# A change to a kernel

A Trainium2 kernel in raw Bass. Each change is traced through the code before it is run; then its result is given, and at the end why.

## The inputs

From the reference program:

~~~python
D_MODEL = 1024
BATCH = 1
SEQ = 1024
DEPTH = 1
DEC_BATCH = 8
DEC_SEQ = 8
PAST_LEN = 256
PAGE_SIZE = 128
HEAD_DIM = 64
N_HEADS = D_MODEL // HEAD_DIM
H_A = (3 * N_HEADS) // 8
G_B = N_HEADS // 4
H_C = N_HEADS - H_A - G_B
W_A = H_A * HEAD_DIM
W_B = G_B * HEAD_DIM
W_C = H_C * HEAD_DIM
MIX_WIDTH = W_A + W_B + W_C
GDN_CONV = 4
GDN_CHUNK = 64
CHUNK = 128
FOX_QBLOCK = 128
D_FF = 2816
FFN_CONV = 3
N_IN = 4 * W_A + 2 * H_A + 2 * W_B + 3 * W_C + H_C
EPS = 1e-6
NEG_INF = -1e30
kernel_name = 'hymba_gdn_gmlp_fox_convffn_step'
~~~

The reference program's inputs, by name, type and shape:

~~~text
x_prompt: float32 [1, 1024, 1024]
x_sample: float32 [8, 8, 1024]
state_gdn_conv: float32 [1, 8, 3, 1152]
state_gdn_S: float32 [1, 8, 6, 64, 64]
cache_fox_k: float32 [1, 20, 128, 6, 64]
cache_fox_v: float32 [1, 20, 128, 6, 64]
cache_fox_logf: float32 [1, 20, 128, 6]
state_ffn_conv: float32 [1, 8, 2, 5632]
page_table: int32 [8, 2]
c_prompt: float32 [1, 1024]
c_sample: float32 [8, 1024]
w_ada: float32 [1, 1024, 6144]
b_ada: float32 [1, 6144]
g_pre_mix: float32 [1, 1024]
g_post_mix: float32 [1, 1024]
g_pre_ffn: float32 [1, 1024]
g_post_ffn: float32 [1, 1024]
w_in: float32 [1, 1024, 3218]
w_out: float32 [1, 1024, 1024]
gdn_conv_w: float32 [1, 4, 1152]
gdn_A_log: float32 [1, 6]
gdn_dt_bias: float32 [1, 6]
gdn_norm_g: float32 [1, 64]
chunk_ln_g: float32 [1, 256]
chunk_ln_b: float32 [1, 256]
chunk_w_s: float32 [1, 4, 128, 128]
chunk_b_s: float32 [1, 4, 128]
fox_f_bias: float32 [1, 6]
w_up: float32 [1, 1024, 5632]
ffn_conv_w: float32 [1, 3, 5632]
w_down: float32 [1, 2816, 1024]
~~~

## The kernel

This version passes the check below. Parts that the changes do not touch are left out, as marked.

~~~python
import math
from contextlib import ExitStack
import concourse.bass as bass
import numpy as np
from concourse import mybir
F32 = mybir.dt.float32
BF16 = mybir.dt.bfloat16
F32R = mybir.dt.float32r
I32 = mybir.dt.int32
ACT = mybir.ActivationFunctionType
ALU = mybir.AluOpType
AX = mybir.AxisListType
P = 128
D = 1024
KD = D // P
# ... lines 16 to 30 left out
KF = D_FF // P
# ... lines 32 to 135 left out
    def __init__(self, eng, sem, base=0):
        self.eng, self.sem, self.base, self.n = eng, sem, base, 0
    def link(self, ins, K=None):
# ... lines 139 to 147 left out
    for sem, n in waits:
# ... lines 149 to 151 left out
        eng.wait_ge(sem, n)
def stage_semaphores(nc, own):
    taken = []
    def clear():
        nc.clear_and_free_semaphores(taken)
        nc.all_engine_barrier()
    own.callback(clear)
    def sem(name, ahead=0):
        taken.append(nc.alloc_semaphore(name=name))
        if ahead:
            nc.sync.sem_inc(taken[-1], ahead)
        return taken[-1]
    return sem
def flat(ap):
    return ap.rearrange("p a n -> p (a n)")
class Kernel:
    pass
def gain_shift(dve, K, n, psx, out, rows):
    if rows == P:
        for k in range(KD):
            last = dve.tensor_scalar(out[:, k, 0:P], psx[:, k, :], K.gain[:, n, k, 0:1], K.shift[:, n, k, 0:1],
                                     ALU.mult, ALU.add)
        return [last]
    steps = []
    for k in range(0, KD, 4):
        o = out[:, k:k + 4, 0:NSAMP].rearrange("p k (b s) -> p k b s", s=SSEQ)
        x = psx[:, k:k + 4, 0:NSAMP].rearrange("p k (b s) -> p k b s", s=SSEQ)
        for kk in range(4):
            g = K.gain[:, n, k + kk, 1:NSEQ].unsqueeze(2).broadcast_to([P, NBATCH, SSEQ])
            steps.append((o[:, kk], x[:, kk], g, ALU.mult))
    for k in range(KD):
        o = out[:, k, 0:NSAMP].rearrange("p (b s) -> p b s", s=SSEQ)
        s = K.shift[:, n, k, 1:NSEQ].unsqueeze(2).broadcast_to([P, NBATCH, SSEQ])
        steps.append((o, o, s, ALU.add))
    return steps
def token_projection(nc, ctx, K):
    with ExitStack() as own:
        sem = stage_semaphores(nc, own)
        sb = lambda n, s, d=F32: own.enter_context(nc.sbuf_tensor(n, s, d))
        NTT = NT + 1
        ROWS = [P] * NT + [NSAMP]
        STEPS = 3 * NTT
        FIRST = 4
        LATE = {2 + 3 * n: FIRST + n for n in range(NGRP - FIRST)}
        TURNED = (0, 1, 2, 3, 6, 7, 8, 9)
        LAST_TURNED = {g: sum(x < g for x in TURNED) for g in range(NGRP)}
        HALVES = 3
        wa = sb("wa", [P, HALVES, 4, 512])
        bT = sb("mod_bT", [P, 6 * KD])
        br = sb("mod_br", [NSEQ, 2, 512])
        cT = sb("cT", [P, KD, NSEQ])
        cs = sb("cs", [P, KD, 32])
        part = sb("mod_part", [P, 2, 512])
        mr = sb("mod_row", [NSEQ, 2, 512])
        modT = sb("modT", [P, 6 * KD, NSEQ])
        raw = K.w_raw
        wA = sb("tp_wA", [P, 2, KD, 512], F32R)
        wB = sb("tp_wB", [P, 2, KD, 384], F32R)
        xt = sb("tp_xt", [P, 2, D])
        junk = sb("tp_junk", [P, D], BF16)
        hs = sb("tp_hs", [P, KD, P])
        uv = sb("tp_uv", [P, 2, 2 * W_B])
        gb = sb("tp_gate", [P, 2, W_A])
        ob = sb("tp_ob", [P, 2, W_B])
        vs = sb("tp_vs", [P, 2, W_C])
        ss = sb("tp_ss", [P, 2, 4])
        mhalf = sb("tp_mhalf", [P, 1])
        st = sb("tp_st", [P, 6])
        mv = sb("tp_mv", [P, 4])
        gn = sb("tp_gn", [P, HD])
        lng = sb("tp_lng", [P, W_B])
        lnb = sb("tp_lnb", [P, W_B])
        wsT = sb("tp_wsT", [P, G_B, P])
        wsT8 = sb("tp_wsT8", [NSAMP, G_B, NSAMP])
        bs = sb("tp_bs", [P, 2, G_B])
        psX = own.enter_context(nc.psum_tensor("tp_psX", [P, KD, P], F32))
        psZ = [own.enter_context(nc.psum_tensor(f"tp_psZ{i}", [P, 512], F32)) for i in range(2)]
        psM = own.enter_context(nc.psum_tensor("tp_psM", [P, 512], F32))
        psP = own.enter_context(nc.psum_tensor("tp_psP", [P, 512], F32))
        psC = own.enter_context(nc.psum_tensor("tp_psC", [P, 512], F32))
# ... lines 232 to 239 stand in the diff
        ln_chain, ln_var, ln_v, ln_r, vln_set, mix_mm, ob_chain, ob_set, gate_set, half_set, ws_set, cv_out = (
            sem("tp_" + n) for n in "ln_chain ln_var ln_v ln_r vln_set mix_mm ob_chain ob_set gate_set half_set ws_set cv_out".split())
        block = own.enter_context(nc.Block())
        def cols(t):
            return slice(t * P, t * P + ROWS[t])
        def weights(s):
            return (wA, wB, wA)[s][:, :, :, 0:TM_PARTS[s][1]]
        @block.sync
        def _(sp):
            def x_load(t):
                after(sp, x_turned, t - 1)
                sp.dma_start(xt[0:ROWS[t], t % 2], K.x[cols(t)]).then_inc(x_in[t % 2], 16)
            def wa_load(g):
                if g not in TURNED:
                    after(sp, comb_out, g - 1)
                    sp.dma_start(br[:, g % 2], K.b_ada[g:g + 1].broadcast_to([NSEQ, 512])).then_inc(br_in[g % 2], 16)
                for half in range(2):
                    x = 2 * g + half
                    after(sp, mod_mm, x - HALVES + 1)
                    sp.dma_start(wa[:, x % HALVES], K.w_ada[g, :, 4 * half:4 * half + 4]).then_inc(wa_in[x % HALVES], 16)
            def raw_load(r):
                s, i = r // 4, r % 4
                c0, n = TM_PARTS[s]
                if r >= 2:
                    sp.wait_ge(wlo_d, min(4, r - 1))
                    after(sp, wlo_p, r - 5)
                sp.dma_start(raw[:, r % 2, :, 0:n], K.w_tm_d[:, 2 * i:2 * i + 2, c0:c0 + n]).then_inc(raw_in[r % 2], 16)
            def v_store(t):
                sp.wait_ge(z_out, 2 * NTT + t + 1)
                sp.dma_start(K.v_out[cols(t)], vs[0:ROWS[t], t % 2]).then_inc(v_out[t % 2], 16)
                sp.dma_start(K.scr_v[cols(t)], vs[0:ROWS[t], t % 2]).then_inc(v_out[t % 2], 16)
            sp.dma_start(cT[:], K.cT).then_inc(c_in, 16)
            wa_load(0)
# ... lines 273 to 279 stand in the diff
            raw_load(0)
            raw_load(1)
            x_load(2)
            for dst, src in ((gn[:], K.gn_d.broadcast_to([P, HD])), (lng[:], K.lng_d.broadcast_to([P, W_B])),
                             (lnb[:], K.lnb_d.broadcast_to([P, W_B])), (wsT[:], K.wsT_d), (wsT8[:], K.wsT8_d),
                             (bs[:], K.bs_d)):
# ... lines 286 to 297 stand in the diff
                if s == 1 and t in (0, 1, 2, 3):
                    raw_load(8 + t)
                if k in LATE:
                    g = LATE[k]
                    if g + 1 < NGRP:
                        wa_load(g + 1)
                if k - 2 in LATE and LATE[k - 2] not in TURNED:
                    g = LATE[k - 2]
                    sp.wait_ge(comb_out, g + 1)
                    sp.dma_start(K.scr[:, g * 512:(g + 1) * 512], mr[:, g % 2]).then_inc(scr_out[g % 2], 16)
                u = k - 3
                if 0 <= u < NTT:
                    sp.wait_ge(ob_set, u + 1)
                    sp.dma_start(K.scr_tok[cols(u), W_A:W_A + W_B], ob[0:ROWS[u], u % 2]).then_inc(ob_out[u % 2], 16)
                if k == STEPS - 4:
                    sp.wait_ge(wlo_d, 4)
                    sp.wait_ge(wlo_p, 7)
                    sp.dma_start(flat(raw[:, 0]), K.w_fm_d[0].rearrange("p k n -> p (k n)")).then_inc(K.w_fm_in, 16)
                if u == NT:
                    sp.dma_start(K.chunk_v, uv[0:NSAMP, NT % 2, W_B:2 * W_B]).then_inc(cv_out, 16)
                u = k - 1 - NTT
                if 0 <= u < NTT:
                    sp.wait_ge(gate_set, u + 1)
                    sp.dma_start(K.scr_tok[cols(u), 0:W_A], gb[0:ROWS[u], u % 2]).then_inc(gate_out[u % 2], 16)
                if k - 1 >= 2 * NTT:
                    v_store(k - 1 - 2 * NTT)
            v_store(NT)
            sp.wait_ge(cv_out, 16)
            for k in range(2):
                n = (NT + 2 - k) // 2
                sp.wait_ge(ob_out[k], 16 * n)
                sp.wait_ge(gate_out[k], 16 * n)
                sp.wait_ge(v_out[k], 32 * n)
                sp.wait_ge(scr_out[k], 32)
        @block.gpsimd
        def _(pool):
            pool.memset(mhalf[:], -0.5).then_inc(half_set, 1)
            pool.memset(cs[:], 0.0).then_inc(cs_clear, 1)
            pool.wait_ge(half_set, 1)
            def norm(t):
                n = ROWS[t]
                pool.wait_ge(sumsq, t + 1)
                pool.tensor_scalar(ss[0:n, t % 2, 1:2], ss[0:n, t % 2, 0:1], 1.0 / D, EPS, ALU.mult, ALU.add).then_inc(ms_set, 1)
                pool.wait_ge(ms_set, t + 1)
                pool.tensor_tensor(ss[0:n, t % 2, 2:3], ss[0:n, t % 2, 1:2], mhalf[0:n], ALU.pow).then_inc(r_set, 1)
            def tril():
                pool.wait_ge(small_in, 96)
                pool.wait_ge(K.cst_in, 32)
                pool.tensor_tensor(wsT[:], wsT[:], K.tri.unsqueeze(1).broadcast_to([P, G_B, P]), ALU.mult).then_inc(ws_set, 1)
                pool.tensor_tensor(wsT8[:], wsT8[:], K.tri8.unsqueeze(1).broadcast_to([NSAMP, G_B, NSAMP]), ALU.mult)\
                    .then_inc(ws_set, 1)
            def lo(t):
                pool.wait_ge(hi_set, t + 1)
                pool.tensor_tensor(K.h_lo[:, :, cols(t)], hs[:, :, 0:ROWS[t]], K.h_hi[:, :, cols(t)], ALU.subtract).then_inc(lo_set, 1)
            def spread(t):
                n = ROWS[t]
                pool.wait_ge(ln_var, t + 1)
                pool.tensor_scalar(mv[0:n, 2:3], mv[0:n, 1:2], EPS, None, ALU.add).then_inc(ln_v, 1)
                pool.wait_ge(ln_v, t + 1)
                pool.tensor_tensor(mv[0:n, 3:4], mv[0:n, 2:3], mhalf[0:n], ALU.pow).then_inc(ln_r, 1)
            def split(r):
                s, i = r // 4, r % 4
                n = TM_PARTS[s][1]
                pool.wait_ge(whi_set, r + 1)
                pool.tensor_tensor(weights(s)[:, 1, 2 * i:2 * i + 2], raw[:, r % 2, :, 0:n], weights(s)[:, 0, 2 * i:2 * i + 2],
                                   ALU.subtract).then_inc(wlo_p, 1)
            norm(0)
            norm(1)
# ... lines 366 to 380 stand in the diff
        def _(pe):
            def turn(t):
                n = ROWS[t]
                pe.wait_ge(xn_set, t + 1)
                after(pe, h_set, t)
                for kk in range(KD):
                    last = pe.transpose(psX[:, kk, 0:n], xt[0:n, t % 2, kk * P:(kk + 1) * P], K.ident[0:n, 0:n])
                last.then_inc(x_turned, 1)
            def project(g):
                for half in range(2):
                    x = 2 * g + half
                    pe.wait_ge(wa_in[x % HALVES], 16 * (x // HALVES + 1))
                    if half == 0:
                        after(pe, part_set, g)
                    for q in range(4):
                        last = pe.matmul(psP[32 * q:32 * q + 32, :], cs[:, 4 * half + q, :], wa[:, x % HALVES, q, :], start=(half == 0),
                                         stop=(half == 1))
                    last.then_inc(mod_mm, 1)
            def combine(g):
                pe.wait_ge(part_set, g + 1)
                after(pe, comb_out, g)
                pick = K.cst[:, C_SEL9:C_SEL9 + NSEQ]
                if g in TURNED:
                    for c in range(4):
                        last = pe.matmul(psC[:, c * NSEQ:(c + 1) * NSEQ], part[:, g % 2, c * P:(c + 1) * P], pick, start=True, stop=True)
                else:
                    last = pe.matmul(psC[0:NSEQ, :], pick, part[:, g % 2, :], start=True, stop=True)
                last.then_inc(comb_mm, 1)
            def gemm(k):
                s, t = k // NTT, k % NTT
                n, w = TM_PARTS[s][1], weights(s)
                if s == 0:
# ... lines 413 to 418 stand in the diff
                        else:
                            pe.wait_ge(wlo_p, 4 * (s - 1) + kk // 2 + 1)
                    for m, (h, x) in enumerate(((K.h_hi, 0), (K.h_hi, 1), (K.h_lo, 0))):
                        last = pe.matmul(psZ[k % 2][0:ROWS[t], 0:n], h[:, kk, cols(t)], w[:, x, kk, :],
                                         start=(kk == 0 and m == 0), stop=(kk == KD - 1 and m == 2))
                last.then_inc(z_mm, 1)
            def mix(t):
                n = ROWS[t]
                if t == 0:
                    pe.wait_ge(ws_set, 2)
                pe.wait_ge(vln_set, t + 1)
                after(pe, ob_set, t)
                for g in range(G_B):
                    w = wsT[:, g, :] if n == P else wsT8[:, g, :]
                    last = pe.matmul(psM[0:n, g * HD:(g + 1) * HD], w, uv[0:n, t % 2, W_B + g * HD:W_B + (g + 1) * HD],
                                     start=True, stop=True)
                last.then_inc(mix_mm, 1)
            pe.wait_ge(c_silu, 1)
            project(0)
            pe.wait_ge(K.cst_in, 32)
            turn(0)
            for g in range(1, FIRST):
                project(g)
                combine(g - 1)
            combine(FIRST - 1)
            turn(1)
            for k in range(STEPS):
# ... lines 446 to 453 stand in the diff
                    project(LATE[k])
                if k - 1 in LATE:
# ... lines 456 to 462 stand in the diff
                n = ROWS[t]
                act.wait_ge(x_in[t % 2], 16 * (t // 2 + 1))
                act.activation(junk[0:n], xt[0:n, t % 2], ACT.Square, accum_out=ss[0:n, t % 2, 0:1]).then_inc(sumsq, 1)
                act.wait_ge(r_set, t + 1)
                act.activation(xt[0:n, t % 2], xt[0:n, t % 2], ACT.Copy, scale=ss[0:n, t % 2, 2:3]).then_inc(xn_set, 1)
            def collect(g):
                act.wait_ge(mod_mm, 2 * g + 2)
                after(act, comb_mm, g - 1)
                act.activation(part[:, g % 2], psP[:], ACT.Copy).then_inc(part_set, 1)
            def split(r):
                s, i = r // 4, r % 4
                n = TM_PARTS[s][1]
                act.wait_ge(raw_in[r % 2], 16 * (r // 2 + 1))
                if s == 2:
                    act.wait_ge(z_mm, NTT)
                act.activation(weights(s)[:, 0, 2 * i:2 * i + 2], raw[:, r % 2, :, 0:n], ACT.Copy).then_inc(whi_set, 1)
            def hi(t):
                act.wait_ge(h_set, t + 1)
                act.activation(K.h_hi[:, :, cols(t)], hs[:, :, 0:ROWS[t]], ACT.Copy).then_inc(hi_set, 1)
            def result(k):
                s, t = k // NTT, k % NTT
                n, z = ROWS[t], psZ[k % 2][0:ROWS[t], 0:TM_PARTS[s][1]]
                act.wait_ge(z_mm, k + 1)
                if s == 0:
                    after(act, ob_set, t - 1)
                    act.activation(uv[0:n, t % 2], z, ACT.Gelu_apprx_tanh).then_inc(z_out, 1)
                elif s == 1:
                    after(act, gate_out[t % 2], 16 * (t // 2))
                    act.activation(gb[0:n, t % 2], z, ACT.Silu).then_inc(z_out, 1)
                else:
                    after(act, v_out[t % 2], 32 * (t // 2))
                    act.activation(vs[0:n, t % 2], z, ACT.Copy).then_inc(z_out, 1)
            norm(0)
            norm(1)
            for g in range(FIRST):
                collect(g)
            split(0)
            split(1)
            hi(0)
            norm(2)
# ... lines 503 to 516 stand in the diff
        @block.vector
        def _(dve):
            ln = Chain(dve, ln_chain)
            oc = Chain(dve, ob_chain)
            def take(g):
                dve.wait_ge(comb_mm, g + 1)
                if g in TURNED:
                    dve.tensor_tensor(modT[:, 4 * g:4 * g + 4, :], psC[:, 0:4 * NSEQ].rearrange("p (c n) -> p c n", c=4),
                                      bT[:, 4 * g:4 * g + 4].unsqueeze(2).broadcast_to([P, 4, NSEQ]), ALU.add).then_inc(comb_out, 1)
                else:
                    if g >= 10:
                        dve.wait_ge(scr_out[g % 2], 16)
                    dve.wait_ge(br_in[g % 2], 16 * (1 if g < 10 else 2))
                    dve.tensor_tensor(mr[:, g % 2], psC[0:NSEQ, :], br[:, g % 2], ALU.add).then_inc(comb_out, 1)
            def split(r):
                s, i = r // 4, r % 4
                n = TM_PARTS[s][1]
                dve.wait_ge(whi_set, r + 1)
                dve.tensor_tensor(weights(s)[:, 1, 2 * i:2 * i + 2], raw[:, r % 2, :, 0:n], weights(s)[:, 0, 2 * i:2 * i + 2],
                                  ALU.subtract).then_inc(wlo_d, 1)
            def gains(n):
                shift, scale = ((0, 1), (3, 4))[n]
                dve.wait_ge(comb_out, (4, 10)[n])
                dve.wait_ge(K.cst_in, 32)
                dve.scalar_tensor_tensor(K.gain[:, n], modT[:, scale * KD:(scale + 1) * KD, :], 1.0,
                                         K.gpre[:, n, :].unsqueeze(2).broadcast_to([P, KD, NSEQ]), ALU.add, ALU.mult).then_inc(g_done, 1)
                dve.tensor_copy(K.shift[:, n], modT[:, shift * KD:(shift + 1) * KD, :]).then_inc(g_done, 1)
                dve.wait_ge(g_done, 2 * n + 2)
            def h(t):
                dve.wait_ge(x_turned, t + 1)
                after(dve, lo_set, t)
                made = gain_shift(dve, K, 0, psX, hs, ROWS[t])
                if t < NT:
                    made[0].then_inc(h_set, 1)
                else:
                    chain = Chain(dve, h_chain)
                    for n, (o, a, b, op) in enumerate(made):
                        ins = dve.tensor_tensor(o, a, b, op)
                        if n == len(made) // 2 - 1:
                            chain.link(ins)
                    ins.then_inc(h_set, 1)
            def moments(t):
                n = ROWS[t]
                dve.wait_ge(z_out, t + 1)
                ln.link(dve.bn_stats(st[0:n], uv[0:n, t % 2, W_B:2 * W_B]))
                dve.bn_aggr(mv[0:n, 0:2], st[0:n]).then_inc(ln_var, 1)
            def layernorm(t):
                n = ROWS[t]
                v = uv[0:n, t % 2, W_B:2 * W_B]
                dve.wait_ge(ln_r, t + 1)
                if t == 0:
                    dve.wait_ge(small_in, 96)
                ln.link(dve.tensor_scalar(v, v, mv[0:n, 0:1], mv[0:n, 3:4], ALU.subtract, ALU.mult))
                ln.link(dve.tensor_tensor(v, v, lng[0:n], ALU.mult))
                dve.tensor_tensor(v, v, lnb[0:n], ALU.add).then_inc(vln_set, 1)
            def gated(t):
                n = ROWS[t]
                o = ob[0:n, t % 2]
                b = bs[0:n, 0 if n == P else 1, :].unsqueeze(2).broadcast_to([n, G_B, HD])
                after(dve, ob_out[t % 2], 16 * (t // 2))
                dve.wait_ge(mix_mm, t + 1)
                oc.link(dve.tensor_tensor(o.rearrange("p (g d) -> p g d", g=G_B),
                                          psM[0:n, 0:W_B].rearrange("p (g d) -> p g d", g=G_B), b, ALU.add))
                dve.tensor_tensor(o, o, uv[0:n, t % 2, 0:W_B], ALU.mult).then_inc(ob_set, 1)
            def gate(t):
                n = ROWS[t]
# ... lines 583 to 588 stand in the diff
            gains(0)
            h(0)
            split(0)
            split(1)
            h(1)
            split(2)
            split(3)
            for k in range(STEPS):
                if 1 <= k <= NTT:
                    moments(k - 1)
                if k + 2 < NTT:
                    h(k + 2)
                if 1 <= k <= NTT:
                    layernorm(k - 1)
                if 2 <= k <= NTT + 1:
                    gated(k - 2)
                if k - 1 in LATE:
                    take(LATE[k - 1])
                    if LATE[k - 1] == 9:
                        gains(1)
                if k - 1 >= NTT and k - 1 < 2 * NTT:
                    gate(k - 1 - NTT)
def feature_projection(nc, ctx, K):
    with ExitStack() as own:
        sem = stage_semaphores(nc, own)
        sb = lambda n, s, d=F32: own.enter_context(nc.sbuf_tensor(n, s, d))
        RING = 2
        wf = sb("fp_w", [P, RING, KD, P])
        w_hi = sb("fp_whi", [P, RING, KD, P], F32R)
        w_lo = sb("fp_wlo", [P, RING, KD, P], F32R)
        zp = sb("fp_zp", [P, 2, TAPS_A - 1 + SEQ])
        zs = sb("fp_zs", [P, 2, NBATCH, TAPS_A - 1 + SSEQ])
        yb = sb("fp_y", [P, 3, TOK])
        sq = sb("fp_sq", [P, PAIRS, TOK])
        rb = sb("fp_r", [32 * PAIRS, TOK])
        prev = sb("fp_prev", [P, FT_A, NBATCH, TAPS_A - 1])
        cw = sb("fp_cw", [P, FT_A, TAPS_A])
        pst = sb("fp_pst", [P, FT_A, TAPS_A - 1])
        sst = sb("fp_sst", [P, FT_A, NBATCH, TAPS_A - 1])
        bias = sb("fp_bias", [P, 2])
        nexpA = sb("fp_nexpA", [P, 1])
        reset = sb("fp_reset", [P, TOK])
        ln = reset[0:2 * H_A]
        rowx = sb("fp_rowx", [P, TOK])
        rowe = sb("fp_rowe", [P, TOK])
        logf = sb("fp_logf", [P, TOK])
        ps = [own.enter_context(nc.psum_tensor(f"fp_ps{i}", [P, 3, 512], F32)) for i in range(2)]
        psR = own.enter_context(nc.psum_tensor("fp_psR", [P, 512], F32))
        psN = own.enter_context(nc.psum_tensor("fp_psN", [P, 512], F32))
        w_in = [sem(f"fp_w_in{k}") for k in range(RING)]
        small_in, fm_mm, fm_out, halo_set = sem("fp_small_in"), sem("fm_mm"), sem("fm_out"), sem("halo_set")
        conv_chain, conv_set, silu_set, st_copied, st_out = (sem("conv_chain"), sem("conv_set"), sem("silu_set"),
                                                             sem("st_copied"), sem("st_out"))
        zero_set, row_act, row_dve, row_mm, row_tm, fin = (sem("zero_set"), sem("row_act"), sem("row_dve"), sem("row_mm"),
                                                           sem("row_tm"), sem("fp_fin"))
        sq_set, n_mm, r_set = sem("fp_sq_set"), sem("fp_n_mm"), sem("fp_r_set")
        r_out, w_hi_set, w_lo_set, v_in = sem("fp_r_out"), sem("fp_w_hi_set"), sem("fp_w_lo_set"), sem("fp_v_in")
        ln_set, row_in = sem("fp_ln_set"), sem("fp_row_in")
        q_out = [sem(f"fp_q_out{k}") for k in range(3)]
        k_out = sem("k_out")
        NQK = 2 * PAIRS
        PIECES = ((0, 512), (512, 512), (SEQ, NSAMP))
        N_BANK = (psN, psR, psN)
        block = own.enter_context(nc.Block())
        @block.sync
        def _(sp):
            sp.dma_start(wf[:, 1], K.w_fm_d[1]).then_inc(w_in[1], 16)
            for dst, src in ((prev[:], K.gprev_d), (cw[:], K.gconv_d), (bias[:], K.bias_d), (reset[32:32 + H_A], K.reset_d[0:H_A]),
                             (reset[64:64 + H_A], K.reset_d[H_A:])):
                sp.dma_start(dst, src).then_inc(small_in, 16)
            sp.dma_start(K.vx[:, 0:NT], K.scr_v[0:SEQ].rearrange("(t p) n -> p t n", p=P)).then_inc(v_in, 16)
            sp.dma_start(K.vx[0:NSAMP, NT], K.scr_v[SEQ:TOK]).then_inc(v_in, 16)
            for i in range(FT):
                if i + RING < FT:
                    if i:
                        sp.wait_ge(w_lo_set, i + 1)
                    sp.dma_start(wf[:, i % RING], K.w_fm_d[i + RING]).then_inc(w_in[i % RING], 16)
                if i == 1:
                    sp.wait_ge(row_dve, 10)
                    sp.dma_start(K.rows[R_LNB:R_LNB + H_A], logf[0:H_A]).then_inc(row_in, 16)
                    sp.dma_start(K.logf_out, logf[64:64 + H_C]).then_inc(k_out, 16)
                    sp.dma_start(K.scr_nd, K.rows[64:64 + H_C, 0:SEQ]).then_inc(k_out, 16)
                a = i - 3
# ... lines 672 to 695 left out
        def _(pe):
            def norm(g, p):
                c, w = PIECES[p]
                if p < 2:
                    pe.wait_ge(sq_set, PAIRS * (g + 1))
                    after(pe, r_set, 3 * g)
                else:
                    pe.wait_ge(r_set, 3 * g + 1)
                for j in range(PAIRS):
                    last = pe.matmul(N_BANK[p][32 * j:32 * j + 32, 0:w], K.cst[:, C_HALF:C_HALF + 32], sq[:, j, c:c + w],
                                     start=True, stop=True)
                last.then_inc(n_mm, 1)
            def turn(t):
                n = P if t < NT else NSAMP
                after(pe, row_tm, t - 1)
                pe.matmul((psR, psN)[t % 2][0:n, 0:5 * H_A], K.rows[:, t * P:t * P + n], K.cst[:, C_COMB:C_COMB + 5 * H_A],
                          start=True, stop=True).then_inc(row_mm, 1)
            for i in range(FT):
# ... lines 714 to 718 left out
                for kk in range(KD):
# ... lines 720 to 723 left out
                    if g is not None and kk == KD - 1:
                        norm(g, 0)
                        norm(g, 1)
                    if 0 <= t <= NT and kk == 1:
# ... lines 728 to 731 left out
                        turn(t)
                    if 0 <= t < NT and kk == 5:
                        turn(t + 1)
                pe.wait_ge(w_lo_set, i + 1)
                for kk in range(KD):
                    if g is not None and kk == KD // 2:
                        norm(g, 2)
# ... lines 739 to 741 left out
            turn(NT)
# ... lines 743 to 750 left out
        def _(pool):
# ... lines 752 to 756 left out
            pool.wait_ge(small_in, 80)
            def split(i):
                pool.wait_ge(w_hi_set, i + 1)
                after(pool, fm_mm, i - 1)
                pool.tensor_tensor(w_lo[:, i % 2], K.w_fm_raw if i == 0 else wf[:, i % 2], w_hi[:, i % 2], ALU.subtract)\
                    .then_inc(w_lo_set, 1)
# ... lines 763 to 775 left out
        def _(act):
            act.wait_ge(zero_set, 3)
            def split(i):
                if i == 0:
                    act.wait_ge(K.w_fm_in, 16)
                else:
                    act.wait_ge(w_in[i % 2], 16 * (i // 2 + i % 2))
                after(act, fm_mm, i - 1)
                act.activation(w_hi[:, i % 2], K.w_fm_raw if i == 0 else wf[:, i % 2], ACT.Copy).then_inc(w_hi_set, 1)
# ... lines 785 to 805 left out
            act.wait_ge(small_in, 80)
# ... lines 807 to 846 left out
        def _(dve):
            dve.wait_ge(small_in, 80)
# ... lines 849 to 870 left out
            def norm(g):
                after(dve, r_out, 16 * PAIRS * g)
                for p, (c, w) in enumerate(PIECES):
                    dve.wait_ge(n_mm, 3 * g + p + 1)
                    dve.tensor_scalar(rb[:, c:c + w], N_BANK[p][0:32 * PAIRS, 0:w], EPS, 1.0 if g else float(HD), ALU.add, ALU.mult)\
                        .then_inc(r_set, 1)
# ... lines 877 to 897 left out
            for i in range(FT_A):
                conv(i)
                if 0 < i <= NQK and i % PAIRS == 0:
                    norm(i // PAIRS - 1)
# ... lines 902 to 905 left out
def forgetting_attention(nc, ctx, K):
    with ExitStack() as own:
        sem = stage_semaphores(nc, own)
# ... lines 909 to 1024 left out
        def _(pe):
# ... lines 1026 to 1037 left out
            def turn(u):
                for hh in range(2):
                    pe.wait_ge(dg_set, 2 * u + hh + 1)
                    for b in range(0, tile_of(u) + 1, 4):
                        n = group_of[u, hh, b]
                        if n >= 2:
                            transposed(pe, n - 2)
                        for x in range(groups[n][3]):
                            last = pe.matmul(psT[n % 2][:, x, :], pb[:, u % 2, hh, (b + x) * P:(b + x + 1) * P], dg[:, u % 2, hh, :],
                                             start=True, stop=True)
                        last.then_inc(t_mm, 1)
# ... lines 1049 to 1095 left out
            for u in range(UNITS + 2):
                if u < UNITS:
                    scores(u)
                if 1 <= u <= UNITS:
                    turn(u - 1)
# ... lines 1101 to 1210 left out
def delta_rule(nc, ctx, K):
    with ExitStack() as own:
        sem = stage_semaphores(nc, own)
# ... lines 1214 to 1387 left out
        def _(pool):
# ... lines 1389 to 1423 left out
            def norm(i):
                n = SIZE[i]
                pool.wait_ge(red_set, i + 1)
                pool.tensor_scalar(ss[0:n, 1], ss[0:n, 0], 1.0 / HD, EPS, ALU.mult, ALU.add).then_inc(rn_chain, 1)
                pool.wait_ge(rn_chain, i + 1)
                pool.tensor_tensor(ss[0:n, 2], ss[0:n, 1], mhalf[0:n], ALU.pow).then_inc(rn_set, 1)
# ... lines 1430 to 1448 left out
            for i in range(NP):
# ... lines 1450 to 1458 left out
                norm(i)
# ... lines 1460 to 1798 left out
            def split(p):
                c, w = PIECES[p]
                after(dve, p_lo, p)
                dve.wait_ge(p_hi, p + 1)
                dve.tensor_tensor(less[:, 0:w], mixed_in[p][0:2 * H, 0:w], parts[0:2 * H, c:c + w], ALU.subtract).then_inc(p_less, 1)
                dve.wait_ge(p_less, p + 1)
                after(dve, p_out, p)
                dve.tensor_copy(mid[:, 0:w], less[:, 0:w]).then_inc(p_mid, 1)
                dve.wait_ge(p_mid, p + 1)
                dve.tensor_tensor(parts[64:SPLIT, c:c + w], less[:, 0:w], mid[:, 0:w], ALU.subtract).then_inc(p_lo, 1)
# ... lines 1809 to 1906 left out
def output_projection(nc, ctx, K):
    with ExitStack() as own:
        sem = stage_semaphores(nc, own)
        sb = lambda n, s, d=F32: own.enter_context(nc.sbuf_tensor(n, s, d))
        NTT = NT + 1
# ... lines 1912 to 1939 left out
        def _(sp):
# ... lines 1941 to 1953 left out
            for t in range(2, NTT):
# ... lines 1955 to 1986 left out
        def _(pe):
# ... lines 1988 to 1998 left out
            def turn(t):
                n = ROWS[t]
                pe.wait_ge(xn_set, t + 1)
                after(pe, h2_set, t)
                for kk in range(KD):
                    last = pe.transpose(psX[:, kk, 0:n], xn[0:n, t % 2, kk * P:(kk + 1) * P], K.ident[0:n, 0:n])
                last.then_inc(turned, 1)
# ... lines 2006 to 2010 left out
            for t in range(FRONT, NTT):
                gemm(t)
                for _ in range(2 if t == FRONT + 1 else 1):
                    turn(turned_to)
# ... lines 2015 to 2028 left out
            turn(NT - 1)
            front(1).then_inc(K.front_mm, 1)
            turn(NT)
# ... lines 2032 to 2074 left out
        def _(dve):
# ... lines 2076 to 2106 left out
            for t in range(1, NTT):
# ... lines 2108 to 2125 left out
def ffn_up(nc, ctx, K):
    with ExitStack() as own:
        sem = stage_semaphores(nc, own)
# ... lines 2129 to 2151 left out
        (small_in, hi_set, lo_set, s_set, td, th_set, mm0, mm, tap_set, e0_set, p1_set, c11_set, u2_set, u3_set, u4_set, c22_set,
         c12_set, c21_set, chain_s, conv_a_set, conv_b_set, gelu_set, y_set, zero_set, halo_a, halo_b, copied_a, copied_b) = (sem("fu_" + n) for n in (
             "small_in hi_set lo_set s_set td th_set mm0 mm tap_set e0_set p1_set c11_set u2_set u3_set u4_set c22_set "
# ... lines 2155 to 2198 left out
        def _(sp):
# ... lines 2200 to 2224 left out
            sp.dma_start(prev[:], K.fprev_d).then_inc(small_in, 16)
            sp.dma_start(cw[:], K.fconv_d).then_inc(small_in, 16)
# ... lines 2227 to 2303 left out
        def _(pool):
# ... lines 2305 to 2349 left out
            pool.wait_ge(small_in, 32)
# ... lines 2351 to 2393 left out
        def _(act):
# ... lines 2395 to 2438 left out
            def first_tap(j, k):
                if j < PLAIN:
                    act.wait_ge(e0_set, half_at(j, k, 1) + 1)
                    if j == 0:
                        act.wait_ge(small_in, 32)
# ... lines 2444 to 2616 left out
def ffn_down(nc, ctx, K):
    with ExitStack() as own:
        sem = stage_semaphores(nc, own)
# ... lines 2620 to 2745 left out
        def _(sp):
# ... lines 2747 to 2760 left out
            def x_load(q):
                if q <= SAMPLE:
                    after(sp, out_set, q - 1)
                sp.dma_start(residual(q), K.scr_x[token_of(q):token_of(q) + rows_of(q)]).then_inc(x_in[q], 16)
# ... lines 2765 to 2771 left out
            for g in range(RING, LAST):
# ... lines 2773 to 2786 left out
                if g in (HF * P7, HF * P7 + 1):
                    x_load(g - HF * P7)
                q = (g - HF * P7 - 9) // 2 + 2
                if (g - HF * P7 - 9) % 2 == 0 and 2 <= q <= SAMPLE:
                    x_load(q)
                if g == HF * P4 + RING:
                    for q in range(SAMPLE + 1, TILES):
                        x_load(q)
# ... lines 2795 to 3083 left out
def build(nc, A, O):
    K = Kernel()
    with ExitStack() as ctx:
        sb = lambda stack, n, s, d=F32, side="left": stack.enter_context(nc.sbuf_tensor(n, s, d, side=side))
        sem = lambda n: ctx.enter_context(nc.semaphore(n))
        K.x, K.cT, K.w_ada, K.b_ada, K.b_adaT, K.cst_d, K.gpre_d = A["x"], A["cT"], A["w_ada"], A["b_ada"], A["b_adaT"], A["cst"], A["gpre"]
        K.dcst_d = A["dcst"]
        K.w_tm_d, K.gn_d, K.lng_d, K.lnb_d, K.wsT_d, K.wsT8_d, K.bs_d = (A[n] for n in "w_tm gn lng lnb wsT wsT8 bs".split())
        K.w_fm_d, K.gprev_d, K.gconv_d, K.bias_d, K.reset_d = (A[n] for n in "w_fm gprev gconv bias reset".split())
        K.page_table, K.ckT, K.cv, K.clf, K.s0_d = (A[n] for n in "page_table ckT cv clf s0".split())
        K.w_out_d, K.gpost_d, K.w_up_d, K.fprev_d, K.fconv_d, K.w_down_d = (
            A[n] for n in "w_out gpost w_up fprev fconv w_down".split())
        K.y, K.v_out, K.chunk_v, K.p_gconv, K.s_gconv, K.k_out, K.logf_out, K.p_S, K.s_S, K.p_fconv, K.s_fconv = (
            O[n] for n in "y v chunk_v p_gconv s_gconv k logf p_S s_S p_fconv s_fconv".split())
        K.scr = nc.dram_tensor("scr_mod", (NSEQ, 6 * D), F32).ap()
        K.scr_x = nc.dram_tensor("scr_x1", (TOK, D), F32).ap()
        K.scr_tok = nc.dram_tensor("scr_tok", (TOK, W_A + W_B), F32).ap()
        K.scr_qkv = nc.dram_tensor("scr_qkv", (NT + 1, P, FT_A, P), F32).ap()
        scr_la = nc.dram_tensor("scr_la", (NT + 1, H_A * (P * P + P)), F32).ap()
        scr_lq = nc.dram_tensor("scr_lq", (NT + 1, P, H_A * P), F32).ap()
        K.la_at = lambda i, n, a: (head_squares(scr_la[i], n) if a else
                                   scr_lq[i, 0:n, 0:H_A * n].rearrange("s (h t) -> s h t", t=n))
        K.la_blocks = lambda i, n: diagonal_blocks(scr_la[i], n)
        K.scr_T = nc.dram_tensor("scr_T", (2, NT + 1, 8 * H_A, 256), F32).ap()
        K.scr_v = nc.dram_tensor("scr_v", (TOK, W_C), F32).ap()
        K.scr_nd = nc.dram_tensor("scr_nd", (H_C, SEQ), F32).ap()
        K.scr_y = nc.dram_tensor("scr_y", (KF, P, TOK), F32).ap()
        K.cst_in = sem("cst_in")
        K.y_kept = [sem(f"y_kept{k}") for k in range(2)]
# ... lines 3113 to 3162 left out
def kernel(**inputs):
# ... lines 3164 to 3180 left out
    turn = lambda v: v.reshape(*v.shape[:-1], 2, KF, P).swapaxes(-3, -2).reshape(v.shape)
    conv = lambda w: np.ascontiguousarray(w.reshape(w.shape[0], -1, P).transpose(2, 1, 0))
    before = lambda s: np.ascontiguousarray(s.reshape(*s.shape[:2], -1, P).transpose(3, 2, 0, 1))
    arrays = {
# ... lines 3185 to 3187 left out
        "b_ada": a["b_ada"].reshape(NGRP, 512), "b_adaT": part(a["b_ada"][0]),
# ... lines 3189 to 3204 left out
        "w_up": tile(up), "fprev": before(turn(a["state_ffn_conv"][0])), "fconv": conv(turn(a["ffn_conv_w"][0])),
# ... lines 3206 to 3235 left out
~~~

## The check

Each version is built for the chip and then run in the instruction-level simulator with its race detector on. The run must end, and the outputs must be finite and agree with the reference within bounds. A version can fail by a data race, a semaphore race, a deadlock, NaN or inf, wrong values, a read of memory that it has not written, or a refusal by the build. The simulator fills memory that was never written with NaN and refuses most reads of bytes that still belong to an earlier tile. The race detector takes semaphore waits and drains, with what follows from them, as order. Queue order serves between TensorE's matmuls and transposes, except in the row-tile case below; on another engine it does not order a compute instruction's write after an earlier compute instruction's read, whatever the distance. It also counts as data races, when nothing orders them, two engines on one PSUM bank and 32-partition quadrant, reads included; two matmuls from different row tiles of one tiling mode into one bank and quadrant; and two Pool instructions in which different Q7 cores both read or both write the same 16 partitions, the cores being counted from each operand's start partition. A wait on an engine's compute instruction covers its earlier compute instructions. Most reads of SBUF or PSUM bytes last written under another tensor's name are refused, padding included.

## Change 1, to the kernel above

~~~diff
--- before.py
+++ after.py
@@ -232,8 +232,8 @@
         wa_in = [sem(f"tp_wa_in{k}") for k in range(HALVES)]
         br_in, scr_out, raw_in, x_in, gate_out, ob_out, v_out = (
             [sem(f"tp_{n}{k}") for k in range(2)] for n in "br_in scr_out raw_in x_in gate_out ob_out v_out".split())
-        c_in, small_in, cs_clear, c_silu, mod_mm, part_set, comb_mm, comb_out, g_done = (
-            sem("tp_" + n) for n in "c_in small_in cs_clear c_silu mod_mm part_set comb_mm comb_out g_done".split())
+        c_in, bT_in, small_in, cs_clear, c_silu, mod_mm, part_set, comb_mm, comb_out, g_done = (
+            sem("tp_" + n) for n in "c_in bT_in small_in cs_clear c_silu mod_mm part_set comb_mm comb_out g_done".split())
         whi_set, wlo_d, wlo_p, sumsq, ms_set, r_set, xn_set, x_turned, h_set, h_chain, hi_set, lo_set, z_mm, z_out = (
             sem("tp_" + n) for n in ("whi_set wlo_d wlo_p sumsq ms_set r_set xn_set x_turned h_set h_chain hi_set lo_set "
                                      "z_mm z_out").split())
@@ -273,7 +273,7 @@
             x_load(0)
             sp.dma_start(K.cst[:], K.cst_d).then_inc(K.cst_in, 16)
             sp.dma_start(K.gpre[:], K.gpre_d).then_inc(K.cst_in, 16)
-            sp.dma_start(bT[:], K.b_adaT).then_inc(c_in, 16)
+            sp.dma_start(bT[:], K.b_adaT).then_inc(bT_in, 16)
             x_load(1)
             for g in range(1, FIRST):
                 wa_load(g)
@@ -286,12 +286,13 @@
                 sp.dma_start(dst, src).then_inc(small_in, 16)
             wa_load(FIRST)
             raw_load(2)
+            x_load(3)
             raw_load(3)
             raw_load(4)
             raw_load(5)
             for k in range(STEPS):
                 s, t = k // NTT, k % NTT
-                if s == 0 and t + 3 < NTT:
+                if s == 0 and 0 < t and t + 3 < NTT:
                     x_load(t + 3)
                 if s == 0 and t in (2, 3):
                     raw_load(4 + t)
@@ -366,15 +367,16 @@
             lo(0)
             norm(2)
             lo(1)
+            norm(3)
             tril()
             for k in range(STEPS):
                 s, t = k // NTT, k % NTT
+                if 0 < k < NTT - 3:
+                    norm(k + 3)
                 if 1 <= k <= NTT:
                     spread(k - 1)
                 if k + 2 < NTT:
                     lo(k + 2)
-                if k + 3 < NTT:
-                    norm(k + 3)
                 if s < 2 and 1 <= t <= 4:
                     split(4 * s + 3 + t)
         @block.tensor
@@ -413,6 +415,8 @@
                     pe.wait_ge(lo_set, t + 1)
                 after(pe, z_out, k - 1)
                 for kk in range(KD):
+                    if k == 0 and kk == KD - 2:
+                        turn(2)
                     if t == 0 and kk % 2 == 0:
                         if s == 0:
                             pe.wait_ge(wlo_d, kk // 2 + 1)
@@ -446,8 +450,6 @@
                 if 0 < k < NTT - 2:
                     turn(k + 2)
                 gemm(k)
-                if k == 0:
-                    turn(2)
                 if 1 <= k <= NTT:
                     mix(k - 1)
                 if k in LATE:
@@ -456,7 +458,7 @@
                     combine(LATE[k - 1])
         @block.scalar
         def _(act):
-            act.wait_ge(c_in, 32)
+            act.wait_ge(c_in, 16)
             act.wait_ge(cs_clear, 1)
             act.activation(cs[:, :, 0:NSEQ], cT[:], ACT.Silu).then_inc(c_silu, 1)
             def norm(t):
@@ -503,14 +505,15 @@
             split(2)
             hi(1)
             split(3)
+            norm(3)
             for k in range(STEPS):
                 s, t = k // NTT, k % NTT
                 if k - 1 in LATE:
                     collect(LATE[k - 1])
+                if 0 < k < NTT - 3:
+                    norm(k + 3)
                 if k + 2 < NTT:
                     hi(k + 2)
-                if k + 3 < NTT:
-                    norm(k + 3)
                 if s < 2 and 1 <= t <= 4:
                     split(4 * s + 3 + t)
                 result(k)
@@ -583,6 +586,7 @@
                 g = gb[0:n, t % 2].rearrange("p (h d) -> p h d", d=HD)
                 dve.wait_ge(z_out, NTT + t + 1)
                 dve.tensor_tensor(g, g, gn[0:n].unsqueeze(1).broadcast_to([n, H_A, HD]), ALU.mult).then_inc(gate_set, 1)
+            dve.wait_ge(bT_in, 16)
             for g in range(FIRST):
                 take(g)
             dve.wait_ge(c_in, 32)
~~~

### Trace

1. The diff, hunk by hunk.
 - Semaphores: adds `bT_in` to the list of names and keeps `c_in`.
 - Sync prologue: the load of `bT` now increments `bT_in` instead of `c_in`.
 - Sync: `x_load(3)` moves in front of `raw_load(3)`; the loop now loads tiles 4 to 8 at t = 1 to 5.
 - Pool: `norm(3)` moves before `tril()`; in the loop `norm(k + 3)` comes first, for k = 1 to 5.
 - Tensor: `turn(2)` moves from after `gemm(0)` to inside it, before kk = 6 (banks of `psX`, beside `psZ[0]`).
 - Scalar start: `act.wait_ge(c_in, 32)` becomes 16.
 - Scalar prologue and loop: `norm(3)` goes after `split(3)`; the loop runs `norm(k + 3)` before `hi(k + 2)`, for k = 1 to 5.
 - Vector: adds `dve.wait_ge(bT_in, 16)` before the takes; the context line `dve.wait_ge(c_in, 32)` after them stays.

2. Sizes: SEQ is 1024, so NT = 8, NTT = 9 and STEPS = 27. The name `bT_in` takes one more semaphore and no SBUF or PSUM.

3. Scalar start. `sp.dma_start(cT[:], K.cT).then_inc(c_in, 16)` is the load this engine needs, since the Silu reads only `cT` and writes `cs`. Can 16 be met by other increments? With `bT` moved to its own semaphore, `cT` is the only source, so 16 means all 16 engine increments of that one DMA. The Trainium skill's DMA page says only the full 16 means the data has landed. `cs_clear` still orders the memset of `cs`. This closes.

4. Readers of `bT`. `take(g)` for g = 0 to 3 reads `bT[:, 4 * g:4 * g + 4]`. Previously the order came through the Scalar wait at 32, then `c_silu`, `mod_mm`, `part_set` and `comb_mm`. Now `dve.wait_ge(bT_in, 16)` stands before the first take, and the later takes are on the same engine after it. The reads are covered.

5. The remaining waits on `c_in`. After the four takes the Vector stream has `dve.wait_ge(c_in, 32)`, then `gains(0)`. What raises `c_in` to 32? In the sync block the line for `cT` adds 16. The line for `bT` now reads `.then_inc(bT_in, 16)`. The lines around it are `x_load(0)` on `x_in[0]`, two loads on `K.cst_in`, and `x_load(1)` on `x_in[1]`. The small loads go to `small_in`, the `wa_load` copies to `wa_in` and `br_in`, and the `raw_load` copies to `raw_in`. The helper `stage_semaphores` adds an `ahead` count only when given one, and `c_in` is made by `sem("tp_" + n)` with ahead = 0. The Pool, Tensor, Scalar and Vector blocks of this stage are all shown between the kernel text and the hunks, and none increments `c_in`. Its final value is therefore 16, and the Vector wait for 32 is never met.

6. What the stuck Vector engine holds up. `gains(0)` and `h(0)` never issue, so `h_set` stays 0.
 - Tensor: `project(0)` to `combine(FIRST - 1)` need only `part_set` and `comb_out`, which the takes before the wait supply. `turn(0)` needs `xn_set` 1. Then `turn(1)` waits through `after(pe, h_set, t)` for `h(0)` and stops.
 - Scalar: collects 0 to 3, `split(0)` and `split(1)` run; `hi(0)` stops at `act.wait_ge(h_set, 1)`.
 - Pool: after norms 0 and 1, `lo(0)` stops at `hi_set` 1.
 - Sync: `x_load(2)` can pass, as `x_turned` is 1; `raw_load(2)` waits for `wlo_d` 1, which Vector's `split(0)` would give, and stops.
 No engine can move.

7. Could a race be met before that stop? The moved `x_load(3)`, `norm(3)` and in-gemm `turn(2)` all lie beyond the stopping points of step 6, so they never run. What does run is the prologue, changed only by the split of the semaphores, and steps 3 and 4 closed both accesses there.

8. The reordering, looked at for itself. Would `x_load(3)` ahead of `raw_load(3)` form a cycle? It waits for `x_turned` 2, that is `turn(1)`, which needs `h(0)` and `xn_set` 2. Neither depends on raw chunk 3, since `h(0)` stands before Vector's `split(0)`. No cycle comes from it.

9. `turn(2)` inside `gemm(0)` needs `xn_set` 3 and `h_set` 2. Scalar's `norm(2)` precedes `split(2)`, and Vector's `h(1)` precedes `split(2)`, so both come without any part of `gemm(0)`. `psX` is a different tensor from `psZ[0]`, and its transposes leave the accumulation bank alone. `last` is assigned again by the matmuls that follow at kk = 6 and 7, and `turn` keeps its own local one.

10. Loop trips of `norm`. At k = 1 Scalar's `norm(4)` waits for `x_load(4)`, issued by sync at t = 1 after `x_turned` 3, which `turn(2)` in `gemm(0)` supplies. Pool runs `norm(4)` before `spread(0)`, and `norm(4)` does not need `spread(0)`. At k = 5 the tile is 8 on all three engines; at k = 6 none is left. For tile 3 the slot of `xt` is 1, freed by `turn(1)`; `ss[:, 1]` was last used by `norm(1)`, whose Pool read precedes `r_set` 2, already awaited by Scalar. These orders hold.

11. Weighing. The reordering closes. The one fault is the stale count of 32 on `c_in` in the Vector stream, with only 16 ever delivered. It is certain on every schedule and comes before any new access of the loop. The forecast is a hang in the first stage.

Verdict before the run: it deadlocks (chance of passing: 2 in 100).

### Result

The version deadlocked.

~~~text
DeadlockException: Deadlock detected!
simulate(): machine quiescent with 39 timeline(s) still parked — deadlock:
  core 0 I-1417: parked on SemWait { wait: SyncWait { sync_type: semaphore, id: 139, ant_name: Some("tp_h_set"), wait_mode: sem_ge_imm, wait_value: Some(1), wait_reg: None }, receive_overhead_ns: 8 }
  core 0 I-1598: parked on SemWait { wait: SyncWait { sync_type: semaphore, id: 121, ant_name: Some("tp_c_in"), wait_mode: sem_ge_imm, wait_value: Some(32), wait_reg: None }, receive_overhead_ns: 11 }
  core 0 I-257: parked on SemWait { wait: SyncWait { sync_type: semaphore, id: 141, ant_name: Some("tp_hi_set"), wait_mode: sem_ge_imm, wait_value: Some(1), wait_reg: None }, receive_overhead_ns: 35 }
[cut]
~~~

## Trying a fix

Step 5 found it: I-1598 is the Vector wait for `tp_c_in` 32, while only the `cT` load still adds 16. `tp_h_set` 1 and `tp_hi_set` 1 are the stops of step 6. The wait orders nothing that `dve.wait_ge(bT_in, 16)` leaves open, so it goes.

~~~diff
--- before.py
+++ after.py
@@ -590,5 +590,4 @@
             for g in range(FIRST):
                 take(g)
-            dve.wait_ge(c_in, 32)
             gains(0)
             h(0)
~~~

Without the stale wait, `gains(0)` and `h(0)` follow the takes, and `bT` is ordered by `bT_in` at 16. `gains(0)` has its own waits on `comb_out` and `K.cst_in`, and Vector does not read `cT`. No semaphore or space is added. The risk is a fault that the hang hid in the moved `x_load`, `norm` and `turn(2)`; the counts for tiles 3 to 8 close, so a pass is likely. Chance of passing: 92 in 100.

The patched version passed the check.

The run confirms that the deleted wait was what stopped the stage, and that the moved `x_load`, `norm` and `turn(2)` pass with it gone; the patched version was not run on a chip. No run tested the moved parts one by one. The patch cures the fault and gives up no overlap and no part of the change. Lowering the Vector wait to 16 would also close the count, but Vector does not read `cT`.

## Why change 1 failed

A wait for at least a count ends only if the increments already made and those still to come reach that count together, and here the code's own arithmetic decides it. Before the change the `cT` and `bT` loads both raised `c_in`, which made 32 reachable. A chip would hang too: the Trainium skill's page on debugging hangs names an unsatisfiable semaphore wait as a usual cause. The chip case was not run.

The trace in hindsight. The forecast of a hang was right. Step 5 decided it by counting every increment of `c_in`, and step 6 followed the stall through the other engines. Step 6 also places the stop of sync rightly, at `raw_load(2)`: `wa_load(FIRST)` before it waits for `comb_out` 3 and for `mod_mm` 7 at most, and the four takes and four projects give 4 and 8. Its Tensor line is loose: the takes supply only `comb_out`, while `part_set` comes from Scalar's collects, and the projects also need `c_silu` and `wa_in`. All of these arrive, so the stop at `turn(1)` stands. The patched version keeps the reordering and passes, which agrees with steps 8 to 10.

To carry over. When one of two loads that share a semaphore is moved to a semaphore of its own, recount the final value of the old one and check every wait on it, on every engine, including waits in unchanged context lines.
